# A change to a kernel

A Trainium2 kernel in Tile. Each change is traced through the code before it is run; then its result is given, and at the end why.

## The inputs

From the reference program:

~~~python
D_MODEL = 1024
BATCH = 1
SEQ = 256
DEPTH = 2
D_MIX = D_MODEL
D_LRU = 3 * D_MODEL // 8
D_RET = 3 * D_MODEL // 8
D_SSM = D_MIX - D_LRU - D_RET
LRU_HEADS = 6
LRU_BLOCK = D_LRU // LRU_HEADS
CONV_WIDTH = 4
LRU_C = 8.0
RET_HEADS = 6
RET_HEAD_DIM = D_RET // RET_HEADS
RET_CHUNK = 128
ROPE_BASE = 10000.0
SSM_GROUP = 16
SSM_GROUPS = D_SSM // SSM_GROUP
SSM_STATE = 64
D_FF = ((8 * D_MODEL // 3 + 255) // 256) * 256
N_IN = 2 * D_LRU + 4 * D_RET + D_SSM
SPLITS = (D_LRU, 2 * D_LRU, 2 * D_LRU + D_RET, 2 * D_LRU + 2 * D_RET,
          2 * D_LRU + 3 * D_RET, 2 * D_LRU + 4 * D_RET)
N_MOD = 9
DEEPNORM_ALPHA = (2.0 * DEPTH) ** 0.25
DEEPNORM_BETA = (8.0 * DEPTH) ** -0.25
MACARON_HALF = 0.5
LN_EPS = 1e-5
kernel_name = "hymba_style_lru_retention_s5_macaron_deepnorm"
F32 = jnp.float32
~~~

The reference program's inputs, by name, type and shape:

~~~text
x: float32 [1, 256, 1024]
c: float32 [1, 1024]
positions: int32 [1, 256]
ada_w: float32 [2, 1024, 9216]
ada_b: float32 [2, 9216]
ln_g: float32 [2, 3, 1024]
ln_b: float32 [2, 3, 1024]
ffn1_w1: float32 [2, 1024, 2816]
ffn1_w3: float32 [2, 1024, 2816]
ffn1_w2: float32 [2, 2816, 1024]
mix_w_in: float32 [2, 1024, 2560]
conv_w: float32 [2, 4, 384]
conv_b: float32 [2, 384]
lru_wa: float32 [2, 6, 64, 64]
lru_ba: float32 [2, 384]
lru_wx: float32 [2, 6, 64, 64]
lru_bx: float32 [2, 384]
lru_lam: float32 [2, 384]
ret_gn_g: float32 [2, 384]
ret_gn_b: float32 [2, 384]
ssm_lam_re: float32 [2, 16, 64]
ssm_lam_im: float32 [2, 16, 64]
ssm_log_step: float32 [2, 16]
ssm_b_re: float32 [2, 16, 64, 16]
ssm_b_im: float32 [2, 16, 64, 16]
ssm_c_re: float32 [2, 16, 16, 64]
ssm_c_im: float32 [2, 16, 16, 64]
ssm_d: float32 [2, 256]
ssm_w_glu: float32 [2, 256, 256]
ssm_b_glu: float32 [2, 256]
mix_w_out: float32 [2, 1024, 1024]
ffn2_w1: float32 [2, 1024, 2816]
ffn2_w3: float32 [2, 1024, 2816]
ffn2_w2: float32 [2, 2816, 1024]
~~~

## The kernel

This version passes the check below. Parts that the changes do not touch are left out, as marked.

~~~python
import math
from contextlib import ExitStack
import concourse.bass as bass
import concourse.tile as tile
from concourse import mybir
from concourse._compat import with_exitstack
F32 = mybir.dt.float32
F32R = mybir.dt.float32r
I32 = mybir.dt.int32
AF = mybir.ActivationFunctionType
ALU = mybir.AluOpType
PSUM = bass.MemoryType.PSUM
L, D, T, FF = 2, 1024, 256, 2816
KD = D // 128
H, DH, CH = 6, 64, 128
ALPHA = (2.0 * L) ** 0.25
EPS = 1e-5
MAGIC = 1.5 * 2.0 ** 23
TWO_PI = 2.0 * math.pi
PI_IN = 3.1415925
C_ID, C_MASK, C_QD, C_KD, C_INV, C_END = 0, 128, 896, 1280, 1286, 1318
R_LNG, R_LNB, R_CW, R_CB, R_BA, R_BX, R_LAM = 0, 24, 48, 60, 63, 66, 69
R_SD, R_BG, R_LR, R_LI, R_LS, R_C = 72, 74, 76, 84, 96, 104
def _cw_parts():
    import numpy as np
    parts, rest = [], TWO_PI
    for _ in range(3):
        m, e = math.frexp(rest)
        p = math.floor(m * 2 ** 11) / 2 ** 11 * 2.0 ** e
        parts.append(p)
        rest -= p
    parts.append(float(np.float32(rest)))
    return parts
CW = _cw_parts()
def _consts():
    import numpy as np
    c = np.zeros((128, C_END), np.float32)
    c[:, C_ID:C_ID + 128] = np.eye(128, dtype=np.float32)
    lg = np.log1p(-np.exp2(-5.0 - np.arange(H)))
    i = np.arange(CH, dtype=np.float64)
    diff = i[None, :] - i[:, None]
    m = np.where(diff[:, None, :] >= 0, np.exp(lg[None, :, None] * np.maximum(diff, 0)[:, None, :]), 0.0)
    c[:, C_MASK:C_QD] = (m[:, [0, 2, 4, 1, 3, 5]] * DH ** -0.5).reshape(128, H * CH)
    qd = np.exp(lg[:, None] * (i + 1.0)[None, :])
    for h in range(H):
        c[(h % 2) * 64:(h % 2) * 64 + 64, C_QD + (h // 2) * 128:C_QD + (h // 2) * 128 + 128] = qd[h]
    c[:, C_KD:C_INV] = (np.exp(lg[None, :] * (CH - 1 - i)[:, None]) * DH ** -0.5)
    half = DH // 2
    c[:, C_INV:C_END] = (10000.0 ** (-(np.arange(half, dtype=np.float32) / np.float32(half)).astype(np.float64)))[None, :]
    return c
HB = 4
RB = 3
@with_exitstack
def trunk_kernel(ctx: ExitStack, tc: tile.TileContext, a: dict, cst: bass.AP, out: bass.AP):
    nc = tc.nc
    V, S, G, PE, SP = nc.vector, nc.scalar, nc.gpsimd, nc.tensor, nc.sync
    cp = ctx.enter_context(tc.tile_pool(name="cp", bufs=1))
    wp = ctx.enter_context(tc.tile_pool(name="wp", bufs=HB))
    s4 = ctx.enter_context(tc.tile_pool(name="s4", bufs=13))
    s2 = ctx.enter_context(tc.tile_pool(name="s2", bufs=12))
    sm = ctx.enter_context(tc.tile_pool(name="sm", bufs=8))
    pr = ctx.enter_context(tc.tile_pool(name="pr", bufs=4, space=PSUM))
    py = ctx.enter_context(tc.tile_pool(name="py", bufs=2, space=PSUM))
    dp = ctx.enter_context(tc.tile_pool(name="dp", bufs=1, space=bass.MemoryType.DRAM))
    def t4(shape, name, dt=F32):
        return s4.tile(shape, dt, tag="s4", name=name)
    def t2(shape, name, dt=F32):
        return s2.tile(shape, dt, tag="s2", name=name)
    def small(shape, name):
        return sm.tile(shape, F32, tag="sm", name=name)
    def tiny(shape, name):
        return sm.tile(shape, F32, tag="ti", name=name, bufs=10)
    def bank(name):
        return pr.tile([128, 512], F32, tag="r", name=name)
    def acc2(name):
        return py.tile([128, 1024], F32, tag="y", name=name)
    cs = cp.tile([128, C_END], F32, name="cs")
    ident = cs[:, C_ID:C_ID + 128]
    cond = cp.tile([128, KD], F32, name="cond")
    ones = cp.tile([128, 1], F32, name="ones")
    mhalf = cp.tile([128, 6], F32, name="mhalf")
    PT = cp.tile([128, L, 128], F32, name="PT")
    abT = cp.tile([128, L, 72], F32, name="abT")
    x_res = cp.tile([128, 2, D], F32, name="x_res")
    xTh = cp.tile([128, 2, KD, 128], F32R, name="xTh")
    xTl = cp.tile([128, 2, KD, 128], F32R, name="xTl")
    modFM = cp.tile([128, L, 12, KD], F32, name="modFM")
    SB = cp.tile([128, L, 3, 2, KD], F32, name="SB")
    rc = cp.tile([128, 2, 32], F32, name="rc")
    rs = cp.tile([128, 2, 2, 32], F32, name="rs")
    sp8 = cp.tile([128, 2, L, 3], F32, name="sp8")
    ssmq = cp.tile([128, L, 8, 3], F32, name="ssmq")
    cs8 = cp.tile([128, 2, L, 8, 8], F32, name="cs8")
    gates = cp.tile([128, 2, 3, 128], F32, name="gates")
    glu = cp.tile([128, 2, 256], F32, name="glu")
    gn = cp.tile([128, 2, 384], F32, name="gn")
    BT = cp.tile([128, 2, 2, 128], F32, name="BT")
    CT = cp.tile([128, 3, 8, 2, 16], F32, name="CT")
    gtd = {}
    def fm(l, row, n):
        return PT[:, l, row:row + n]
    def reduce_2pi(x, shape, nm, stages=2):
        k = small(shape, nm + "k")
        for st in range(stages):
            u = 4096.0 if (stages == 2 and st == 0) else 1.0
            V.tensor_scalar(k, x, 1.0 / (TWO_PI * u), MAGIC, op0=ALU.mult, op1=ALU.add)
            V.tensor_scalar(k, k, MAGIC, None, op0=ALU.subtract)
            for p in CW:
                V.scalar_tensor_tensor(out=x, in0=k, scalar=-p * u, in1=x, op0=ALU.mult, op1=ALU.add)
        V.tensor_scalar(x, x, PI_IN, -PI_IN, op0=ALU.min, op1=ALU.max)
    def cos_arg(dst, x):
        V.tensor_scalar(dst, x, -1.0, None, op0=ALU.mult)
        V.tensor_tensor(dst, dst, x, op=ALU.min)
        V.tensor_scalar(dst, dst, math.pi / 2, None, op0=ALU.add)
    class Piece:
        def __init__(self, shape, src, nm, lo_eng):
            raw = wp.tile([128, 2048], F32, tag="raw", name=nm, bufs=RB)
            n = shape[0] * shape[1]
            SP.dma_start(raw[:, :n].rearrange("p (k f) -> p k f", k=shape[0]), src)
            hi = wp.tile([128, 2048], F32R, tag="wh", name=nm + "h")
            lo = wp.tile([128, 2048], F32R, tag="wl", name=nm + "l")
            S.copy(hi[:, :n], raw[:, :n])
            lo_eng.tensor_tensor(lo[:, :n], raw[:, :n], hi[:, :n].bitcast(F32), op=ALU.subtract)
            self.hi = hi[:, :n].rearrange("p (k f) -> p k f", k=shape[0])
            self.lo = lo[:, :n].rearrange("p (k f) -> p k f", k=shape[0])
    descs = []
    def add_desc(shape, src, nm, eng=None):
        descs.append((shape, src, nm, eng or V))
    def rows_k(w, r0, r1, c0, c1):
        return w[r0:r1, c0:c1].rearrange("(k p) f -> p k f", p=128)
    def ffn_descs(l, s):
        w1, w3, w2 = [a[f"ffn{1 if s == 0 else 2}_{n}"][l] for n in ("w1", "w3", "w2")]
        for c in range(5):
            for w, nm in ((w1, "w1"), (w3, "w3")):
                for h in range(2):
                    add_desc([4, 512], rows_k(w, h * 512, h * 512 + 512, 512 * c, 512 * c + 512), f"{nm}{l}{s}{c}{h}",
                             G if (c == 0 and nm == "w3") else None)
            if c:
                for i in range(2):
                    r0 = 512 * (c - 1) + 256 * i
                    add_desc([2, 1024], rows_k(w2, r0, r0 + 256, 0, D), f"w2{l}{s}{c - 1}{i}")
        for w, nm in ((w1, "w1"), (w3, "w3")):
            add_desc([8, 256], rows_k(w, 0, D, 2560, FF), f"{nm}{l}{s}5")
        for i in range(3):
            r0 = 2048 + 256 * i
            add_desc([2, 1024], rows_k(w2, r0, r0 + 256, 0, D), f"w2{l}{s}4{i}")
    OUT_ORDER = [(0, 1), (6, 7), (2, 3), (4, 5)]
    def mixer_descs(l):
        win, wout = a["mix_w_in"][l], a["mix_w_out"][l]
        def cols(c0, nm, eng=None):
            add_desc([8, 256], rows_k(win, 0, D, c0, c0 + 256), f"{nm}{l}", eng)
        for i in range(3):
            cols(768 + 256 * i, f"wq{i}", G if i == 2 else None)
        cols(2304, "wus")
        for i in range(3):
# ... lines 156 to 158 left out
        for k0, k1 in OUT_ORDER:
            add_desc([2, 1024], rows_k(wout, k0 * 128, k1 * 128 + 128, 0, D), f"wo{l}{k0}")
    for l in range(L):
        ffn_descs(l, 0)
# ... lines 163 to 166 left out
    def pump():
        while st["live"] < HB and st["next"] < len(descs):
            ready.append(Piece(*descs[st["next"]]))
            st["next"] += 1
            st["live"] += 1
    def take():
        if not ready:
            pump()
        return ready.pop(0)
    def release(n=1):
        st["live"] -= n
    evq, postq, finq, bgq = [], [], [], []
    rate = [0.0, 0.0]
    def run(q):
        items, q[:] = list(q), []
        for f in items:
            f()
    def set_bg(items, slots):
        bgq.extend(items)
        rate[0] = len(bgq) / slots
        rate[1] = 0.0
    def slot():
        run(evq)
        pump()
        rate[1] += rate[0]
        while rate[1] >= 1.0 and bgq:
            bgq.pop(0)()
            rate[1] -= 1.0
    def flush_bg():
        while bgq:
            bgq.pop(0)()
    def mm3(o, lh, ll, rh, rl, start, stop):
        PE.matmul(o, lh, rh, start=start, stop=False)
        PE.matmul(o, lh, rl, start=False, stop=False)
        PE.matmul(o, ll, rh, start=False, stop=stop)
    def ada_vec(l, j, fast=False):
        box = {}
        def item(q):
            if q == 0:
                box["a"] = t4([128, D], f"ada{l}_{j}")
            acc = box["a"]
            for k in range(2):
                kk = 2 * q + k
                raw = t4([128, D], f"adaw{l}_{j}_{kk}")
                SP.dma_start(raw, a["ada_w"][l, kk * 128:(kk + 1) * 128, j * D:(j + 1) * D])
                if kk == 0:
                    V.tensor_scalar(acc, raw, cond[:, 0:1], None, op0=ALU.mult)
                else:
                    V.scalar_tensor_tensor(out=acc, in0=raw, scalar=cond[:, kk:kk + 1], in1=acc,
                                           op0=ALU.mult, op1=ALU.add)
            if q == 3:
                if fast:
                    fin()
                else:
                    finq.append(fin)
        def fin():
            aa = box["a"]
            ps = bank(f"adas{l}_{j}")
            for k in range(KD):
                PE.matmul(ps[:, k:k + 1], aa[:, k * 128:(k + 1) * 128], ones)
            V.tensor_tensor(modFM[:, l, j, :], ps[:, 0:KD], abT[:, l, 8 * j:8 * j + 8], op=ALU.add)
            if j % 3 == 2:
                finq.append(gate_row)
        def gate_row():
            pt = bank(f"gtt{l}_{j}")
            PE.transpose(pt[0:32, 0:128], modFM[:, l, j:j + 4, :].rearrange("p j k -> p (j k)"), ident)
            row = small([32, 128], f"gtr{l}_{j}")
            S.mul(row, pt[0:32, 0:128], 1.0 if j == 5 else 0.5)
            gtd[l, j // 3] = dp.tile([D], F32, name=f"gtd{l}_{j}")
            SP.dma_start(gtd[l, j // 3].rearrange("(k p) -> k p", p=128), row[0:8, :])
        return [lambda q=q: item(q) for q in range(4)]
    def ln_of(l, s):
        return (l, s - 1) if s else ((l - 1, 2) if l else None)
    def make_SB(l, s):
        sh, sc = modFM[:, l, 3 * s, :], modFM[:, l, 3 * s + 1, :]
        So, Bo = SB[:, l, s, 0, :], SB[:, l, s, 1, :]
        V.tensor_scalar(So, sc, 1.0, None, op0=ALU.add)
        prev = ln_of(l, s)
        if prev is None:
            V.tensor_copy(Bo, sh)
        else:
            pl, ps = prev
            V.tensor_tensor(Bo, So, fm(pl, R_LNB + 8 * ps, 8), op=ALU.mult)
            V.tensor_tensor(Bo, Bo, sh, op=ALU.add)
            V.tensor_tensor(So, So, fm(pl, R_LNG + 8 * ps, 8), op=ALU.mult)
    def to_features(l, s, t):
        pss, ms = [], []
        for h in range(2):
            ps = bank(f"xt{l}{s}{t}{h}")
            for k in range(4):
                kk = 4 * h + k
                PE.transpose(ps[:, k * 128:(k + 1) * 128], x_res[:, t, kk * 128:(kk + 1) * 128], ident)
            pss.append(ps)
            ms.append(t2([128, 4, 128], f"m{l}{s}{t}{h}"))
        for h in range(2):
            for k in range(4):
                kk = 4 * h + k
                Sk, Bk = SB[:, l, s, 0, kk:kk + 1], SB[:, l, s, 1, kk:kk + 1]
                src = pss[h][:, k * 128:(k + 1) * 128]
                if h == 0:
                    V.tensor_scalar(ms[h][:, k, :], src, Sk, Bk, op0=ALU.mult, op1=ALU.add)
                else:
                    S.activation(ms[h][:, k, :], src, AF.Identity, bias=Bk, scale=Sk)
            hi = xTh[:, t, 4 * h:4 * h + 4, :]
            if h == 0:
                V.tensor_copy(hi, ms[h])
            else:
                S.copy(hi, ms[h])
            V.tensor_tensor(xTl[:, t, 4 * h:4 * h + 4, :], ms[h], hi.bitcast(F32), op=ALU.subtract)
    def bcast_row(src, nm):
        b = t4([128, D], nm)
        SP.dma_start(b, src.rearrange("(o f) -> o f", o=1).to_broadcast([128, D]))
        return b
    class End:
        def __init__(self, l, s, nxt):
            self.l, self.s, self.nxt = l, s, nxt
            self.gt = bcast_row(gtd[l, s], f"gt{l}{s}")
            self.g = bcast_row(a["ln_g"][l, s], f"lng{l}{s}")
            self.b = bcast_row(a["ln_b"][l, s], f"lnb{l}{s}")
        def norm(self, t, y):
            l, s = self.l, self.s
            xr = x_res[:, t, :]
            tm = t4([128, D], f"tm{l}{s}{t}")
            st_ = tiny([128, 2, 6], f"st{l}{s}{t}")
            V.tensor_tensor(tm, y, self.gt, op=ALU.mult)
# ... lines 292 to 302 left out
            S.activation(xr[:, 512:1024], xr[:, 512:1024], AF.Identity, bias=nm, scale=rstd)
            if self.nxt is None:
                for h in range(2):
                    hs = slice(h * 512, (h + 1) * 512)
                    V.tensor_tensor(xr[:, hs], xr[:, hs], self.g[:, hs], op=ALU.mult)
                    V.tensor_tensor(xr[:, hs], xr[:, hs], self.b[:, hs], op=ALU.add)
                    SP.dma_start(out[0, t * 128:(t + 1) * 128, hs], xr[:, hs])
        def features(self, t):
            if self.nxt is None:
                return
            to_features(*self.nxt, t)
            xr = x_res[:, t, :]
            G.tensor_tensor(xr, xr, self.g, op=ALU.mult)
            G.tensor_tensor(xr, xr, self.b, op=ALU.add)
    def ffn(l, s, nxt, xT1, late):
        widths = [512] * 5 + [256]
        y = [acc2(f"y{l}{s}{t}") for t in range(2)]
        h1, h3, sl, gT = {}, {}, {}, {}
        def up(ps, t, p, ks, n):
            for k in ks:
                kk = k % p.hi.shape[1]
                mm3(ps[:, :n], xTh[:, t, k, :], xTl[:, t, k, :], p.hi[:, kk, :], p.lo[:, kk, :], k == 0, k == KD - 1)
        def silu(c, t):
            n = widths[c]
            sl[t] = t2([128, 512], f"sl{l}{s}{c}{t}")
            S.activation(sl[t][:, :n], h1[t][:, :n], AF.Silu)
        def gate(c, t):
            n = widths[c]
            g = sl[t]
            V.tensor_tensor(g[:, :n], h3[t][:, :n], g[:, :n], op=ALU.mult)
            postq.append(lambda: trans(c, t, g))
        def trans(c, t, g):
            n = widths[c]
            ps = bank(f"gp{l}{s}{c}{t}")
            for k in range(n // 128):
                PE.transpose(ps[:, k * 128:(k + 1) * 128], g[:, k * 128:(k + 1) * 128], ident)
            def evac():
                gh = t2([128, 512], f"gh{l}{s}{c}{t}", F32R)
                gl = t2([128, 512], f"gl{l}{s}{c}{t}", F32R)
                S.copy(gh[:, :n], ps[:, :n])
                V.tensor_tensor(gl[:, :n], ps[:, :n], gh[:, :n].bitcast(F32), op=ALU.subtract)
                gT[c, t] = (gh, gl)
            evq.append(evac)
        def down(c, t, p, i):
            gh, gl = gT[c, t]
            for kk in range(2):
                k = 2 * i + kk
                ks = slice(k * 128, (k + 1) * 128)
                for h in range(2):
                    hs = slice(h * 512, (h + 1) * 512)
                    mm3(y[t][:, hs], gh[:, ks], gl[:, ks], p.hi[:, kk, hs], p.lo[:, kk, hs],
                        c == 0 and k == 0, c == 5 and k == 1)
        slot()
        p = [take() for _ in range(4)]
        for t in range(2):
# ... lines 358 to 364 left out
            if t:
                release()
            else:
                xT1()
            evq.append(lambda t=t: silu(0, t))
            run(postq)
            slot()
            h3[t] = bank(f"h3{l}{s}0{t}")
# ... lines 373 to 378 left out
            evq.append(lambda t=t: gate(0, t))
            run(postq)
        for c in range(1, 5):
            n = widths[c]
            for hh, nm in ((h1, "h1"), (h3, "h3")):
                for half in range(2):
# ... lines 385 to 391 left out
                    release()
                    run(postq)
                for t in range(2):
                    evq.append(lambda t=t, c=c, f=(silu if hh is h1 else gate): f(c, t))
            for i in range(2):
                slot()
# ... lines 398 to 400 left out
                release()
                run(postq)
                if i == 1:
                    run(finq)
            if c == 3:
                late()
                run(finq)
                end = End(l, s, nxt)
        slot()
        p = [take(), take()]
        for t in range(2):
# ... lines 412 to 416 left out
            up(h3[t], t, p[1], range(8), 256)
            run(postq)
            evq.append(lambda t=t: (silu(5, t), gate(5, t)))
            if t:
# ... lines 421 to 423 left out
        down(4, 0, q[0], 0)
        run(postq)
        run(evq)
        down(4, 0, q[1], 1)
        pump()
# ... lines 429 to 441 left out
        end.norm(1, y[1])
        return lambda: end.features(1)
    def rotary_tables():
        posi = tiny([128, 2, 1], "posi_f")
        posi = sm.tile([128, 2, 1], I32, tag="posi", name="posi", bufs=1)
        SP.dma_start(posi, a["positions"].rearrange("b (t p o) -> p (b t) o", p=128, o=1))
        posf = tiny([128, 2], "posf")
        V.tensor_copy(posf, posi[:, :, 0])
# ... lines 450 to 476 left out
    def ssm_steps():
        lr, li = PT[:, :, R_LR:R_LR + 8], PT[:, :, R_LI:R_LI + 8]
        sh = [128, L, 8]
        mag, er, ei = ssmq[:, :, :, 0], ssmq[:, :, :, 1], ssmq[:, :, :, 2]
        def angles():
            dt, x, thv = tiny(sh, "sdt"), tiny(sh, "sx"), small(sh, "sth")
            S.activation(dt, PT[:, :, R_LS:R_LS + 8], AF.Exp)
            V.tensor_tensor(x, lr, dt, op=ALU.mult)
            S.activation(mag, x, AF.Exp)
            V.tensor_tensor(thv, li, dt, op=ALU.mult)
            reduce_2pi(thv, sh, "sth")
            an = small([128, L, 8, 8], "san")
            for n in range(8):
                V.tensor_scalar(an[:, :, :, n], thv, float(2 ** n), None, op0=ALU.mult)
            av = an.rearrange("p l j n -> p (l j n)")
            reduce_2pi(av, [128, L * 64], "san", stages=1)
            cav = small([128, L * 64], "sca")
            cos_arg(cav, av)
            S.activation(cs8[:, 0].rearrange("p l j n -> p (l j n)"), cav, AF.Sin)
            S.activation(cs8[:, 1].rearrange("p l j n -> p (l j n)"), av, AF.Sin)
        def steps():
            zr, zi, den, d2 = [tiny(sh, f"sz{i}") for i in range(4)]
            V.tensor_tensor(zr, mag, cs8[:, 0, :, :, 0], op=ALU.mult)
            V.tensor_tensor(zi, mag, cs8[:, 1, :, :, 0], op=ALU.mult)
            V.tensor_scalar(zr, zr, 1.0, None, op0=ALU.subtract)
            V.tensor_tensor(den, lr, lr, op=ALU.mult)
            V.tensor_tensor(d2, li, li, op=ALU.mult)
            V.tensor_tensor(den, den, d2, op=ALU.add)
            V.reciprocal(den, den)
            V.tensor_tensor(er, zr, lr, op=ALU.mult)
            V.tensor_tensor(d2, zi, li, op=ALU.mult)
            V.tensor_tensor(er, er, d2, op=ALU.add)
            V.tensor_tensor(er, er, den, op=ALU.mult)
            V.tensor_tensor(ei, zi, lr, op=ALU.mult)
            V.tensor_tensor(d2, zr, li, op=ALU.mult)
            V.tensor_tensor(ei, ei, d2, op=ALU.subtract)
            V.tensor_tensor(ei, ei, den, op=ALU.mult)
        return [angles, steps]
    class MixParams:
        pass
    def mix_params(l, P):
        box = {}
        def load():
            G.memset(gates, 0.0)
            for w, nm in enumerate(("lru_wa", "lru_wx")):
                for par in range(2):
                    SP.dma_start(gates[par * 64:par * 64 + 64, w, :, par * 64:par * 64 + 64],
                                 a[nm][l].rearrange("(j g) i o -> i j g o", g=2)[:, :, par, :])
            SP.dma_start(glu, a["ssm_w_glu"][l].rearrange("(k p) f -> p k f", p=128))
            for i, nm in enumerate(("ret_gn_g", "ret_gn_b")):
                SP.dma_start(gn[:, i, :], a[nm][l].rearrange("(o f) -> o f", o=1).to_broadcast([128, 384]))
            ld = t4([128, 3, 256], f"ldp{l}")
            wk = t4([128, 4, 256], f"wkp{l}")
            box["b"] = ld[:, 0, :].rearrange("p (i j h) -> p i j h", i=2, h=16)
            for i, nm in enumerate(("ssm_b_re", "ssm_b_im")):
                SP.dma_start(box["b"][:, i], a[nm][l].rearrange("(j g) s h -> (g s) j h", g=2))
            box["c"] = []
            for i, nm in enumerate(("ssm_c_re", "ssm_c_im")):
                cn = ld[:, 1 + i, :].rearrange("p (u d s) -> p u d s", u=2, d=2)
                src = a[nm][l].rearrange("(u g) h s -> (g h) u s", u=2)
                for d in range(2):
                    SP.dma_start(cn[:, :, d, :], src)
                box["c"].append(cn)
            box["E"] = [wk[:, i, :].rearrange("p (j g h) -> p j g h", g=2, h=16) for i in range(2)]
# ... lines 541 to 544 left out
        def b_coef():
# ... lines 546 to 552 left out
            for par in range(2):
                ph = slice(par * 64, par * 64 + 64)
                V.tensor_tensor(box["E"][0][ph, :, par, :], pre[ph, 0], pim[ph, 1], op=ALU.subtract)
                V.tensor_tensor(box["E"][1][ph, :, par, :], pre[ph, 1], pim[ph, 0], op=ALU.add)
            finq.append(bc_trans)
        def bc_trans():
            for i in range(2):
# ... lines 560 to 564 left out
            for i in range(2):
                ps = bank(f"ctp{l}{i}")
                for u in range(2):
                    PE.transpose(ps[:, u * 128:(u + 1) * 128], box["c"][i][:, u].rearrange("p d s -> p (d s)"), ident)
                pv = ps[:, 0:256].rearrange("p (j g h) -> p j g h", g=2, h=16)
                for par in range(2):
                    ph = slice(par * 64, par * 64 + 64)
                    if i == 0:
                        S.copy(CT[ph, 0, :, par, :], pv[ph, :, par, :])
                        S.mul(CT[ph, 1, :, par, :], pv[ph, :, par, :], -1.0)
                    else:
                        S.mul(CT[ph, 2, :, par, :], pv[ph, :, par, :], -1.0)
        def tables():
            tcs = [t4([128, 8, 128], f"tc{l}"), t4([128, 8, 128], f"ts{l}")]
            G.memset(tcs[0][:, :, 0:1], 1.0)
            G.memset(tcs[1][:, :, 0:1], 0.0)
            for n in range(7):
                m = 2 ** n
                cb = cs8[:, 0, l, :, n:n + 1].to_broadcast([128, 8, m])
                sb = cs8[:, 1, l, :, n:n + 1].to_broadcast([128, 8, m])
                c0, s0 = tcs[0][:, :, 0:m], tcs[1][:, :, 0:m]
                w = t2([128, 8, 64], f"tw{l}{n}")[:, :, 0:m]
                c1, s1 = tcs[0][:, :, m:2 * m], tcs[1][:, :, m:2 * m]
                G.tensor_tensor(c1, c0, cb, op=ALU.mult)
                G.tensor_tensor(w, s0, sb, op=ALU.mult)
                G.tensor_tensor(c1, c1, w, op=ALU.subtract)
                G.tensor_tensor(s1, s0, cb, op=ALU.mult)
                G.tensor_tensor(w, c0, sb, op=ALU.mult)
                G.tensor_tensor(s1, s1, w, op=ALU.add)
            P.tcs = tcs
            mg = t4([128, 8, 128], f"mg{l}")
            G.tensor_copy(mg, ssmq[:, l, :, 0:1].to_broadcast([128, 8, 128]))
            G.memset(mg[:, :, 0:1], 0.0)
            P.mg = mg
            P.mag = ssmq[:, l, :, 0:1]
            P.e128 = (cs8[:, 0, l, :, 7:8], cs8[:, 1, l, :, 7:8])
        return [load, b_coef, tables]
    def mixer(l, P, nxt, xT1):
        qk = [t4([128, 12, 64], f"qk{l}{t}") for t in range(2)]
        zq = [None, None]
        def mm_t(o, t, p):
            for k in range(KD):
                mm3(o, xTh[:, t, k, :], xTl[:, t, k, :], p.hi[:, k, :], p.lo[:, k, :], k == 0, k == KD - 1)
        def mm_f(o, p, cc):
            w = slice(cc * 128, (cc + 1) * 128)
            for k in range(KD):
                mm3(o, p.hi[:, k, w], p.lo[:, k, w], xTh[:, :, k, :], xTl[:, :, k, :], k == 0, k == KD - 1)
        def rot(t, c):
            zc = zq[t][:, c * 384:c * 384 + 384].rearrange("p (h r i) -> p h r i", r=2, i=32)
            cb = rc[:, t, :].rearrange("p (a b i) -> p a b i", a=1, b=1).to_broadcast([128, 6, 2, 32])
            A = t2([128, 6, 2, 32], f"ra{l}{t}{c}")
            B = t2([128, 6, 2, 32], f"rb{l}{t}{c}")
            V.tensor_tensor(A, zc, cb, op=ALU.mult)
            for r in range(2):
                sb = rs[:, t, r, :].rearrange("p (a i) -> p a i", a=1).to_broadcast([128, 6, 32])
                V.tensor_tensor(B[:, :, r, :], zc[:, :, 1 - r, :], sb, op=ALU.mult)
            G.tensor_tensor(qk[t][:, 6 * c:6 * c + 6, :].rearrange("p h (r i) -> p h r i", r=2), A, B, op=ALU.add)
        slot()
        p = [take() for _ in range(3)]
        zq[0] = acc2(f"zq{l}0")
        for i in range(3):
            mm_t(zq[0][:, i * 256:(i + 1) * 256], 0, p[i])
            if i == 1:
                xT1()
        run(postq)
        us = t2([128, 2, 256], f"uss{l}")
        bu = bank(f"us{l}")
        pu = take()
        for cc in range(2):
            mm_f(bu[:, cc * 256:(cc + 1) * 256], pu, cc)
        release()
        S.copy(us.rearrange("p u t -> p (u t)"), bu)
# ... lines 637 to 639 left out
        zq[1] = acc2(f"zq{l}1")
        up = t4([128, 3, 259], f"up{l}")
        G.memset(up[:, :, 0:3], 0.0)
        gl = t4([128, 3, 256], f"glr{l}")
        uc = t4([128, 3, 256], f"uc{l}")
        tcv, tsv = P.tcs
        v = [[None] * 2 for i in range(2)]
        bl = [None] * 3
        def lru_in(i):
            bl[i] = bank(f"bl{l}{i}")
            p = take()
            for cc in range(2):
                mm_f(bl[i][:, cc * 256:(cc + 1) * 256], p, cc)
            release()
        def conv(j):
            S.activation(uc[:, j, :], up[:, j, 0:256], AF.Identity, bias=fm(l, R_CB + j, 1), scale=fm(l, R_CW + j, 1))
            for k in range(1, 4):
                V.scalar_tensor_tensor(out=uc[:, j, :], in0=up[:, j, k:k + 256], scalar=fm(l, R_CW + 3 * k + j, 1),
                                       in1=uc[:, j, :], op0=ALU.mult, op1=ALU.add)
        bb = [None] * 8
        def bu_mm(*js):
            for j in js:
                bb[j] = bank(f"bu{l}{j}")
                rr = slice(32 * (j % 4), 32 * (j % 4) + 32)
                for i in range(2):
                    PE.matmul(bb[j][:, i * 256:i * 256 + 256], BT[rr, i, j // 4, :], us[rr, j // 4, :])
        def bu_rot(*js):
            for j in js:
                u = j // 4
                if j % 4 == 0:
                    for i in range(2):
                        v[u][i] = t4([128, 2, 4, 128], f"v{l}{u}{i}")
                src = bb[j].rearrange("p (c t) -> p c t", c=4)
                p1 = t2([128, 4, 128], f"p1{l}{j}")
# ... lines 674 to 688 left out
                        V.tensor_tensor(y2, q, qe, op=ALU.mult)
                        V.tensor_tensor(y1, y1, y2, op=op)
                        V.tensor_tensor(y1, y1, P.mag[:, js], op=ALU.mult)
                        V.tensor_tensor(v[u][i][:, 1, :, 0:1], v[u][i][:, 1, :, 0:1], y1, op=ALU.add)
                for i in range(2):
                    vf = v[u][i][:, ch].rearrange("p j t -> p (j t)")
                    V.tensor_tensor_scan(vf, mg, vf, 0.0, op0=ALU.mult, op1=ALU.add)
        ybox = {}
        def y_part(u):
            if not ybox:
                ybox["y"] = bank(f"yssm{l}")
            yps = ybox["y"]
            js = slice(4 * u, 4 * u + 4)
            for ch in range(2):
                for n, (i, tab, ci) in enumerate(((0, tcv, 0), (1, tsv, 1), (0, tsv, 2), (1, tcv, 2))):
                    p = t2([128, 4, 128], f"pr{l}{ch}{u}{n}")
                    V.tensor_tensor(p, v[u][i][:, ch], tab[:, js, :], op=ALU.mult)
                    for jj in range(4):
                        PE.matmul(yps[32 * jj:32 * jj + 32, u * 256 + ch * 128:u * 256 + ch * 128 + 128],
                                  CT[:, ci, 4 * u + jj].rearrange("p g h -> p (g h)"), p[:, jj, :],
                                  start=(n == 0), stop=(n == 3))
        def zq1(i):
            mm_t(zq[1][:, i * 256:(i + 1) * 256], 1, p[i])
            release()
        zq1(0)
        bu_mm(0, 1)
        bu_rot(0, 1)
        slot()
        zq1(1)
        bu_mm(2, 3)
        bu_rot(2, 3)
        slot()
        zq1(2)
        lru_in(0)
        for c in range(2):
            rot(1, c)
        slot()
        S.copy(up[:, 0:2, 3:259], bl[0].rearrange("p (u t) -> p u t", u=2))
        bu_mm(4, 5)
        lru_in(1)
        scan(0)
        bu_rot(4, 5)
        for j in range(2):
            conv(j)
        bu_mm(6, 7)
        S.copy(up[:, 2, 3:259], bl[1][:, 0:256])
        slot()
        bu_rot(6, 7)
        conv(2)
        lru_in(2)
        slot()
        S.activation(gl[:, 0, :], bl[1][:, 256:512], AF.Gelu_apprx_tanh)
        S.activation(gl[:, 1:3, :], bl[2].rearrange("p (u t) -> p u t", u=2), AF.Gelu_apprx_tanh)
        qT, kT, pm, gs, gb, vv = {}, {}, {}, {}, {}, {}
        qTd = t2([128, 384], f"qTd{l}")
        def ret_T(t):
            for w_, dst, nm in ((0, qT, "qT"), (1, kT, "kT")):
                tp = bank(f"qkt{l}{t}{w_}")
                for i in range(3):
                    PE.transpose(tp[:, i * 128:(i + 1) * 128],
                                 qk[t][:, 6 * w_ + 2 * i:6 * w_ + 2 * i + 2, :].rearrange("p h d -> p (h d)"), ident)
                dst[t] = t2([128, 384], f"{nm}{l}{t}")
                S.copy(dst[t], tp[:, 0:384])
                if t == 1 and w_ == 0:
                    V.tensor_tensor(qTd, tp[:, 0:384], cs[:, C_QD:C_KD], op=ALU.mult)
        def ret_scores(t):
            sc = acc2(f"sc{l}{t}")
            for h in range(H):
                ph = slice((h % 2) * 64, (h % 2) * 64 + 64)
                hc = slice((h // 2) * 128, (h // 2) * 128 + 128)
                sc0 = (h % 2) * 512 + (h // 2) * 128
                PE.matmul(sc[:, sc0:sc0 + 128], kT[t][ph, hc], qT[t][ph, hc])
            pm[t] = t4([128, 2, 384], f"pm{l}{t}")
            for rr in range(2):
                V.tensor_tensor(pm[t][:, rr, :], sc[:, rr * 512:rr * 512 + 384],
                                cs[:, C_MASK + rr * 384:C_MASK + rr * 384 + 384], op=ALU.mult)
        r = t4([128, 3, 256], f"r{l}")
        iu = t4([128, 3, 256], f"iu{l}")
        rg = {}
        for j in range(3):
# ... lines 769 to 772 left out
            S.activation(iu[:, j, :], rg[j][:, 256:512], AF.Sigmoid, bias=fm(l, R_BX + j, 1))
        ret_T(0)
        scan(1)
        kd0 = t2([128, 6, 64], f"kd0{l}")
        V.tensor_tensor(kd0, qk[0][:, 6:12, :], cs[:, C_KD:C_INV].rearrange("p (h o) -> p h o", o=1)
                        .to_broadcast([128, 6, 64]), op=ALU.mult)
        za = [bank(f"za{l}{t}") for t in range(2)]
        p = take()
        for t in range(2):
            mm_t(za[t][:, 0:256], t, p)
        release()
        av = t4([128, 3, 256], f"av{l}")
        for j in range(3):
            S.activation(av[:, j, :], r[:, j, :], AF.Exp, scale=sp8[:, 1, l, j:j + 1])
            S.activation(r[:, j, :], r[:, j, :], AF.Tanh, scale=sp8[:, 0, l, j:j + 1])
        V.tensor_tensor(iu, iu, uc, op=ALU.mult)
        S.activation(uc, av, AF.Square)
        V.scalar_tensor_tensor(out=r, in0=uc, scalar=1.0, in1=r, op0=ALU.add, op1=ALU.mult)
        S.activation(r, r, AF.Sqrt)
        G.memset(av[:, :, 0:1], 0.0)
        ret_scores(0)
        ret_T(1)
        slot()
        p = take()
        for t in range(2):
            mm_t(za[t][:, 256:512], t, p)
        release()
        y_part(0)
        for t in range(2):
            vv[t] = t2([128, 384], f"vv{l}{t}")
            gs[t] = t2([128, 384], f"gs{l}{t}")
            S.copy(vv[t], za[t][:, 0:384])
            S.activation(gs[t][:, 0:128], za[t][:, 384:512], AF.Silu)
        ret_scores(1)
        V.tensor_tensor(iu, iu, r, op=ALU.mult)
        hs = r
        V.tensor_tensor_scan(hs.rearrange("p j t -> p (j t)"), av.rearrange("p j t -> p (j t)"),
                             iu.rearrange("p j t -> p (j t)"), 0.0, op0=ALU.mult, op1=ALU.add)
        V.tensor_tensor(hs, hs, gl, op=ALU.mult)
        def put(k0, nk, src, ts=range(2)):
            for t in ts:
                hi = xTh[:, t, k0:k0 + nk, :]
                sv = src[:, :, t * 128:(t + 1) * 128]
                S.copy(hi, sv)
                V.tensor_tensor(xTl[:, t, k0:k0 + nk, :], sv, hi.bitcast(F32), op=ALU.subtract)
        kv = t2([128, 3, 2, 64], f"kv{l}")
        G.memset(kv, 0.0)
        kvp = bank(f"kvp{l}")
        for i in range(3):
            PE.matmul(kvp[:, i * 128:(i + 1) * 128], kd0[:, 2 * i:2 * i + 2, :].rearrange("p h d -> p (h d)"),
                      vv[0][:, i * 128:(i + 1) * 128])
        kvv = kvp[:, 0:384].rearrange("p (i r e) -> p i r e", r=2, e=64)
        for rr in range(2):
            S.copy(kv[rr * 64:rr * 64 + 64, :, rr, :], kvv[rr * 64:rr * 64 + 64, :, rr, :])
        ov, dvs, vars_ = {}, {}, {}
        def ret_out(t):
            o = bank(f"o{l}{t}")
            if t == 1:
                for i in range(3):
                    PE.matmul(o[:, i * 128:(i + 1) * 128], qTd[:, i * 128:(i + 1) * 128],
                              kv[:, i].rearrange("p r e -> p (r e)"), start=(i == 0), stop=False)
            for h in range(H):
                hd = slice(h * 64, (h + 1) * 64)
                PE.matmul(o[:, hd], pm[t][:, h % 2, (h // 2) * 128:(h // 2) * 128 + 128], vv[t][:, hd],
                          start=(t == 0), stop=(t == 0 or h == H - 1))
            ov[t] = o[:, 0:384].rearrange("p (h d) -> p h d", d=64)
        def gn_a(t):
            mu = tiny([128, 6, 1], f"mu{l}{t}")
            V.tensor_reduce(mu, ov[t], axis=mybir.AxisListType.X, op=ALU.add)
# ... lines 842 to 851 left out
        def gn_b(t):
            dv, var = dvs[t], vars_[t]
            V.tensor_tensor(dv, dv, var.to_broadcast([128, 6, 64]), op=ALU.mult)
            dvf = dv.rearrange("p h d -> p (h d)")
            G.tensor_tensor(dvf, dvf, gn[:, 0, :], op=ALU.mult)
            G.tensor_tensor(dvf, dvf, gn[:, 1, :], op=ALU.add)
        def ret_put(t):
            dvf = dvs[t].rearrange("p h d -> p (h d)")
            tp = bank(f"yrt{l}{t}")
            for i in range(3):
                PE.transpose(tp[:, i * 128:(i + 1) * 128], dvf[:, i * 128:(i + 1) * 128], ident)
            hi = xTh[:, t, 3:6, :]
            tv = tp[:, 0:384].rearrange("p (k t) -> p k t", k=3)
            S.copy(hi, tv)
            V.tensor_tensor(xTl[:, t, 3:6, :], tv, hi.bitcast(F32), op=ALU.subtract)
        ret_out(0)
        gn_a(0)
        y_part(1)
        ys = t2([128, 2, 256], f"ys{l}")
        for u in range(2):
            V.scalar_tensor_tensor(out=ys[:, u, :], in0=us[:, u, :], scalar=fm(l, R_SD + u, 1),
                                   in1=ybox["y"][:, u * 256:(u + 1) * 256], op0=ALU.mult, op1=ALU.add)
        S.activation(ys, ys, AF.Gelu_apprx_tanh)
        ret_out(1)
        gn_b(0)
        slot()
        gn_a(1)
        gn_b(1)
        zb = [bank(f"zb{l}{t}") for t in range(2)]
        p = take()
        for t in range(2):
            mm_t(zb[t][:, 0:256], t, p)
        release()
        put(0, 3, hs)
        gps = bank(f"glups{l}")
        for o in range(2):
            for k in range(2):
                PE.matmul(gps[:, o * 256:(o + 1) * 256], glu[:, k, o * 128:(o + 1) * 128], ys[:, k, :],
                          start=(k == 0), stop=(k == 1))
        sg = t2([128, 2, 256], f"sg{l}")
        for o in range(2):
            S.activation(sg[:, o, :], gps[:, o * 256:(o + 1) * 256], AF.Sigmoid, bias=fm(l, R_BG + o, 1))
        V.tensor_tensor(sg, sg, ys, op=ALU.mult)
        for t in range(2):
            S.activation(gs[t][:, 128:384], zb[t][:, 0:256], AF.Silu)
            dvf = dvs[t].rearrange("p h d -> p (h d)")
            V.tensor_tensor(dvf, dvf, gs[t], op=ALU.mult)
        slot()
        put(6, 2, sg)
        run(finq)
        run(finq)
        end = End(l, 1, nxt)
        y = [acc2(f"ym{l}{t}") for t in range(2)]
        def outp(t, p, n, first, last):
            for i, k in enumerate(OUT_ORDER[n]):
                for h in range(2):
                    hs_ = slice(h * 512, (h + 1) * 512)
                    mm3(y[t][:, hs_], xTh[:, t, k, :], xTl[:, t, k, :], p.hi[:, i, hs_], p.lo[:, i, hs_],
                        first and i == 0, last and i == 1)
        p = take()
        for t in range(2):
            outp(t, p, 0, True, False)
            ret_put(t)
        release()
        slot()
        q = [take() for _ in range(3)]
        for i in range(3):
            outp(0, q[i], i + 1, False, i == 2)
        end.norm(0, y[0])
        for i in range(3):
            slot()
            outp(1, q[i], i + 1, False, i == 2)
            release()
            if i == 1:
                end.features(0)
        end.norm(1, y[1])
        return lambda: end.features(1)
    row_tiles = {}
    def param_loads(l):
        r = row_tiles[l, 0] = t4([128, 128], f"rows{l}")
        r2 = row_tiles[l, 1] = t4([128, 128], f"arows{l}")
        ls = row_tiles[l, 2] = tiny([128, 2, 1], f"ls{l}")
        G.memset(r, 0.0)
        G.memset(r2, 0.0)
        yield r2[0:72, :], a["ada_b"][l].rearrange("(k p) -> k p", p=128)
        yield r[R_LNG:R_LNG + 24, :], a["ln_g"][l].rearrange("s (k p) -> (s k) p", p=128)
# ... lines 938 to 945 left out
    def param_transposes():
        for l in range(L):
            r, r2, ls = [row_tiles[l, i] for i in range(3)]
            V.tensor_copy(r[R_LS:R_LS + 8, :].rearrange("j (g s) -> j g s", g=2),
                          ls[R_LS:R_LS + 8].to_broadcast([8, 2, 64]))
            pt = bank(f"pt{l}")
            PE.transpose(pt[:, 0:128], r, ident)
            PE.transpose(pt[:, 128:256], r2, ident)
            S.copy(PT[:, l, :], pt[:, 0:128])
            S.copy(abT[:, l, :], pt[:, 128:200])
    with tc.manual_schedule():
        cfm = tiny([128, KD, 1], "cfm")
        SP.dma_start(cfm, a["c"].rearrange("b (k p o) -> p (b k) o", p=128, o=1))
        SP.dma_start(cs, cst)
        G.memset(ones, 1.0)
        G.memset(mhalf, -0.5)
        G.memset(modFM, 0.0)
        cth = tiny([128, KD], "cth")
        S.activation(cth, cfm[:, :, 0], AF.Tanh, scale=0.5)
        V.scalar_tensor_tensor(out=cond, in0=cth, scalar=1.0, in1=cfm[:, :, 0], op0=ALU.add, op1=ALU.mult)
        V.tensor_scalar(cond, cond, 0.5, None, op0=ALU.mult)
        loads = [x for l in range(L) for x in param_loads(l)]
        items = ada_vec(0, 1, fast=True) + ada_vec(0, 0, fast=True)
        for n, it in enumerate(items):
            if n == 3:
                param_transposes()
            it()
            if n < 2:
                for dst, src in loads[n * 14:n * 14 + 14]:
                    SP.dma_start(dst, src)
            if n in (4, 5):
                t = n - 4
                SP.dma_start(x_res[:, t, :], a["x"][0, t * 128:(t + 1) * 128, :])
        make_SB(0, 0)
        to_features(0, 0, 0)
        Ps = [MixParams() for _ in range(L)]
        def ada(*mods):
            return [f for l, j in mods for f in ada_vec(l, j)]
        def ffn_late(*todo):
            def f():
                flush_bg()
                run(finq)
                run(finq)
                for x in todo:
                    make_SB(*x)
            return f
        nxt_feat = lambda: to_features(0, 0, 1)
        for l in range(L):
            mp = mix_params(l, Ps[l])
            if l == 0:
                bg = [rotary_tables, lru_params] + ssm_steps() + [mp[0]] + ada((0, 2), (0, 3)) + [mp[1], mp[2]] \
                    + ada((0, 4), (0, 6), (0, 7), (0, 5))
            else:
                bg = ada((1, 5), (1, 6), (1, 7), (1, 8))
                bg = mp[:1] + bg[:4] + mp[1:] + bg[4:]
            set_bg(bg, 20)
            nxt_feat = ffn(l, 0, (l, 1), nxt_feat, ffn_late((l, 1), (l, 2)))
            nxt_feat = mixer(l, Ps[l], (l, 2), nxt_feat)
            if l == 0:
                bg = ada((0, 8), (1, 0), (1, 1), (1, 2), (1, 3), (1, 4))
                todo = [(1, 0)]
            else:
                bg, todo = [], []
            set_bg(bg, 20)
            nxt_feat = ffn(l, 2, (l + 1, 0) if l + 1 < L else None, nxt_feat, ffn_late(*todo))
_INS = ['x', 'c', 'positions', 'ada_w', 'ada_b', 'ln_g', 'ln_b', 'ffn1_w1', 'ffn1_w3', 'ffn1_w2',
        'mix_w_in', 'conv_w', 'conv_b', 'lru_wa', 'lru_ba', 'lru_wx', 'lru_bx', 'lru_lam',
        'ret_gn_g', 'ret_gn_b', 'ssm_lam_re', 'ssm_lam_im', 'ssm_log_step', 'ssm_b_re', 'ssm_b_im',
        'ssm_c_re', 'ssm_c_im', 'ssm_d', 'ssm_w_glu', 'ssm_b_glu', 'mix_w_out',
        'ffn2_w1', 'ffn2_w3', 'ffn2_w2']
def kernel(**inputs):
    import numpy as np
    import concourse.bacc as bacc
    from concourse.bass_utils import run_bass_kernel_spmd
    nc = bacc.Bacc("TRN2", target_bir_lowering=False, num_devices=1, dynamic_dma_scratch_size=1024)
    arrays, aps = {}, {}
    for name in _INS:
        v = np.ascontiguousarray(inputs[name])
        arrays[f"in_{name}_dram"] = v
        aps[name] = nc.dram_tensor(f"in_{name}_dram", v.shape, mybir.dt.from_np(v.dtype), kind="ExternalInput").ap()
    c = _consts()
    arrays["in_cst_dram"] = c
    cst = nc.dram_tensor("in_cst_dram", c.shape, F32, kind="ExternalInput").ap()
    out = nc.dram_tensor("out_0_dram", (1, T, D), F32, kind="ExternalOutput").ap()
    with tile.TileContext(nc) as tc:
        trunk_kernel(tc, aps, cst, out)
    r = run_bass_kernel_spmd(nc, [arrays], core_ids=[0])
    return r.results[0]["out_0_dram"]
~~~

## The check

Each version is built for the chip and then run in the instruction-level simulator with its race detector on. The run must end, and the outputs must be finite and agree with the reference within bounds. A version can fail by a data race, a semaphore race, a deadlock, NaN or inf, wrong values, a read of memory that it has not written, or a refusal by the build. The simulator fills memory that was never written with NaN and refuses most reads of bytes that still belong to an earlier tile. Tile gives a tile its slot at its first write; tiles of one tag take their slots in the order in which the code first writes them, while other ready work may be reordered; a deadlock over slots is found when the kernel is built.

## Change 1, to the kernel above

~~~diff
--- before.py
+++ after.py
@@ -48,6 +48,7 @@
     half = DH // 2
     c[:, C_INV:C_END] = (10000.0 ** (-(np.arange(half, dtype=np.float32) / np.float32(half)).astype(np.float64)))[None, :]
     return c
+FFN_SLOTS, MIX_SLOTS = 26, 9
 HB = 4
 RB = 3
 @with_exitstack
@@ -199,16 +200,23 @@
         PE.matmul(o, lh, rh, start=start, stop=False)
         PE.matmul(o, lh, rl, start=False, stop=False)
         PE.matmul(o, ll, rh, start=False, stop=stop)
-    def ada_vec(l, j, fast=False):
+    def ada_vec(l, j, fast=False, ring=False):
         box = {}
         def item(q):
             if q == 0:
                 box["a"] = t4([128, D], f"ada{l}_{j}")
             acc = box["a"]
+            if ring:
+                rr = wp.tile([128, 2048], F32, tag="raw", name=f"adar{l}_{j}_{q}", bufs=RB)
+                rr = rr.rearrange("p (k f) -> p k f", k=2)
+                SP.dma_start(rr, rows_k(a["ada_w"][l], q * 256, q * 256 + 256, j * D, (j + 1) * D))
             for k in range(2):
                 kk = 2 * q + k
-                raw = t4([128, D], f"adaw{l}_{j}_{kk}")
-                SP.dma_start(raw, a["ada_w"][l, kk * 128:(kk + 1) * 128, j * D:(j + 1) * D])
+                if ring:
+                    raw = rr[:, k, :]
+                else:
+                    raw = t4([128, D], f"adaw{l}_{j}_{kk}")
+                    SP.dma_start(raw, a["ada_w"][l, kk * 128:(kk + 1) * 128, j * D:(j + 1) * D])
                 if kk == 0:
                     V.tensor_scalar(acc, raw, cond[:, 0:1], None, op0=ALU.mult)
                 else:
@@ -898,8 +906,10 @@
             V.tensor_tensor(dvf, dvf, gs[t], op=ALU.mult)
         slot()
         put(6, 2, sg)
+        flush_bg()
         run(finq)
         run(finq)
+        make_SB(l, 2)
         end = End(l, 1, nxt)
         y = [acc2(f"ym{l}{t}") for t in range(2)]
         def outp(t, p, n, first, last):
@@ -979,8 +989,8 @@
         make_SB(0, 0)
         to_features(0, 0, 0)
         Ps = [MixParams() for _ in range(L)]
-        def ada(*mods):
-            return [f for l, j in mods for f in ada_vec(l, j)]
+        def ada(*mods, ring=False):
+            return [f for l, j in mods for f in ada_vec(l, j, ring=ring)]
         def ffn_late(*todo):
             def f():
                 flush_bg()
@@ -994,19 +1004,24 @@
             mp = mix_params(l, Ps[l])
             if l == 0:
                 bg = [rotary_tables, lru_params] + ssm_steps() + [mp[0]] + ada((0, 2), (0, 3)) + [mp[1], mp[2]] \
-                    + ada((0, 4), (0, 6), (0, 7), (0, 5))
+                    + ada((0, 4), (0, 6))
             else:
-                bg = ada((1, 5), (1, 6), (1, 7), (1, 8))
+                bg = ada((1, 3), (1, 4), (1, 6), (1, 7))
                 bg = mp[:1] + bg[:4] + mp[1:] + bg[4:]
-            set_bg(bg, 20)
-            nxt_feat = ffn(l, 0, (l, 1), nxt_feat, ffn_late((l, 1), (l, 2)))
+            set_bg(bg, FFN_SLOTS)
+            nxt_feat = ffn(l, 0, (l, 1), nxt_feat, ffn_late((l, 1)))
+            if l == 0:
+                bg = ada((0, 7), (0, 5), ring=True)
+            else:
+                bg = ada((1, 5), ring=True)
+            set_bg(bg, MIX_SLOTS)
             nxt_feat = mixer(l, Ps[l], (l, 2), nxt_feat)
             if l == 0:
-                bg = ada((0, 8), (1, 0), (1, 1), (1, 2), (1, 3), (1, 4))
+                bg = ada((0, 8), (1, 0), (1, 1), (1, 2))
                 todo = [(1, 0)]
             else:
-                bg, todo = [], []
-            set_bg(bg, 20)
+                bg, todo = ada((1, 8)), []
+            set_bg(bg, FFN_SLOTS)
             nxt_feat = ffn(l, 2, (l + 1, 0) if l + 1 < L else None, nxt_feat, ffn_late(*todo))
 _INS = ['x', 'c', 'positions', 'ada_w', 'ada_b', 'ln_g', 'ln_b', 'ffn1_w1', 'ffn1_w3', 'ffn1_w2',
         'mix_w_in', 'conv_w', 'conv_b', 'lru_wa', 'lru_ba', 'lru_wx', 'lru_bx', 'lru_lam',
~~~

### Trace

1. Hunks in order.
- `FFN_SLOTS, MIX_SLOTS = 26, 9`: pacing constants.
- `ada_vec(..., ring=False)`: with `ring`, one [128, 2048] tile of tag `raw` (pool `wp`, RB = 3) takes both 128-row blocks by one DMA. `acc` remains a `t4` tile (tag `s4`, 13 slots).
- Mixer, after `put(6, 2, sg)`: `flush_bg()` before the two `run(finq)`, then `make_SB(l, 2)`.
- `ada(*mods, ring=False)` passes the flag on.
- Main loop: modulation vectors move between phases. The mixer gets (0,7),(0,5) for layer 0 and (1,5) for layer 1.

2. Is the ring view right? `rows_k(a["ada_w"][l], q*256, q*256+256, ...)` gives [128, 2, 1024], where k is row block 2q+k. `rr` is [128, 2, 1024], and `raw = rr[:, k, :]` pairs with `cond[:, kk:kk+1]` for kk = 2q+k. For q = 3 the rows are 768 to 1023. The operands are fp32 in SBUF on VectorE, as before. The index closes.

3. Can the `raw` ring block against `Piece`? A `Piece` reads its raw tile with `S.copy` and `lo_eng.tensor_tensor`, both issued in the constructor; a ring tile is read by two VectorE operations in the same item. No raw tile waits for a later phase for its last reader, so three slots turn over.

4. Is each vector ready before its reader?
- Layer 0 FFN1 makes j = 2,3,4,6. Late `make_SB(0,1)` reads 3 and 4; `End(0,0)` reads the gate from 2.
- The mixer makes 7 and 5. `flush_bg`, then a first `run(finq)` for both `fin`, then a second for `gate_row` of 5. `make_SB(0,2)` reads 6 and 7; `End(0,1)` reads `gtd[0,1]`.
- FFN2 makes (0,8),(1,0),(1,1),(1,2), for `End(0,2)`, `make_SB(1,0)` and later `End(1,0)`.
- Layer 1: 3,4,6,7 in FFN1, 5 in the mixer, 8 in FFN2. All are in time.
`to_features(l, 2, t)` runs only from `end.features`, after `make_SB(l, 2)`.

5. How long does a mixer `acc` live? At q = 3 it does `finq.append(fin)`, and `fin` reads `aa` in matmuls. Printed mixer code runs `finq` only after `put(6, 2, sg)`. So from its first item until near the mixer's end each `acc` holds one `s4` slot. The ring relieves the weight tiles only.

6. When do the layer 0 accumulators start? Rate = 8/9. Printed mixer slots: the first reaches 0.889, no pop; the second (after `bu_rot(0, 1)`) reaches 1.778 and pops (0,7) q0; the third, fourth and fifth pop q1 to q3; the sixth (after `lru_in(2)`) reaches 1.333 and pops (0,5) q0. The seventh comes after `ret_T(1)`. A slot in the unseen lines could only shift this earlier.

7. Count `s4` in layer 0's mixer, by code order.
- Start: `tcs[0]`, `tcs[1]`, `mg`, and the preceding End's `g`, `b`: 5. `xT1()` ends `g` and `b`: 3.
- `up`, and `qk[0]` (its rotation must precede `ret_T(0)`; its call is not printed): 5.
- `bu_rot(0, 1)`: `v[0][0]`, `v[0][1]`: 7.
- second slot: `ada0_7`: 8. `rot(1, c)`: `qk[1]`: 9.
- `bu_rot(4, 5)`: two more `v`: 11. `conv`: `uc`: 12.
- After `conv(2)`, `up` is dead: 11.
- sixth slot: `ada0_5`: 12. Gelu into `gl`: 13.
All 13 slots are now held: two tables, `mg`, two `qk`, four `v`, `uc`, `gl`, two accumulators.

8. Next come `r` and `iu`, both first written by ScalarE in the `rg` loop (four lines there are unseen; the printed one writes `iu`). Without the accumulators they would be the 12th and 13th, exactly fitting. Here they are the 14th and 15th. Which slots can come free?
- `mg`: last read in `scan(1)`, later in code but on VectorE, whose preceding printed work needs neither tile. So `r` can get that slot.
- `qk[0]`: read by the `kd0` multiply and by both halves of `ret_T(0)`.
- `uc`: read by `iu*uc`, after `iu`. Tables and `v`: needed through `y_part(1)`. `gl`: read after the LRU scan. `qk[1]`: read in `ret_T(1)`. Accumulators: end of the mixer.
So `iu` needs `qk[0]` first.

9. Can `qk[0]` finish while `iu` waits? `bank` has four slots. `rg[0..2]` take three; each is read by the `iu` activation, so all three are held. The first `qkt` tile takes the fourth; its evacuation is `S.copy(dst[t], ...)`, behind `iu` in ScalarE order. ScalarE is a strict FIFO, as the Trainium skill states. The second `qkt` tile, with the k transposes of `qk[0]`, then has no bank. The cycle: `iu` waits for `qk[0]`; `qk[0]` waits for the second transpose group; that waits for a bank; every bank waits for `iu` or for a copy behind it.

10. Does reordering escape? The body is under `tc.manual_schedule()`, which suggests written order. If the q and k copies were both moved ahead of `iu`, `qk[0]` would free and `iu` would fit. Then `av` is next with all 13 held again. `uc` waits for `Square(uc, av)`, so `qk[1]` or a `v` pair would have to be finished early too. An escape needs several such moves.

11. Layer 1 has one accumulator: `iu` takes `mg`'s slot after `scan(1)`, `av` takes `qk[0]`'s. `pm[0]` can take `uc`'s after the `Square` and the VectorE operation that reads it. That layer closes; layer 0 does not.

12. Weighing: values, ring and readiness all close. The accumulators (0,7) and (0,5), parked until `run(finq)`, push the 13-slot `s4` pool to 15 live tiles at `iu`, and the four PSUM banks close the loop. The build is expected to report a slot deadlock. The remaining doubt is how freely the scheduler reorders ScalarE's copies.

Verdict before the run: it deadlocks (chance of passing: 12 in 100).

### Result

The version deadlocked.

~~~text
DeadlockException: Deadlock detected!
Tile qkt001_2541 (needed by I-2542, InstMatmult from kernel.py::756) is waiting for a slot of tag 'r' of pool 'pr' (bufs=4); all of that tag's slots are held by qkt000_2535, rg00_2520, rg01_2525, rg02_2530.
Tile wo04_2956 (needed by I-2957, InstDMACopy from kernel.py::120) is waiting for a slot of tag 'raw' of pool 'wp' (bufs=3); all of that tag's slots are held by adar0_5_2_2656, wo02_2869, wo06_2650.
Tile iu0_2519 (needed by I-2524, InstActivation from kernel.py::781) is waiting for a slot of tag 's4' of pool 's4' (bufs=13); all of that tag's slots are held by ada0_5_2435, ada0_7_2111, glr0_2119, qk00_1935, qk01_1936, r0_2518, tc0_1105, ts0_1106, uc0_2120, v000_2151, v001_2152, v010_2400, v011_2401.
If the tiles on a line above must be live at the same time, raise bufs= for their tag or give some of them another tag.
  line 1045, in kernel: with tile.TileContext(nc) as tc:
~~~

## Trying a fix

Steps 5 to 9 found this: iu0_2519 waits for tag 's4' while ada0_7_2111 and ada0_5_2435 are parked until `run(finq)`, and qkt001_2541 closes the cycle over tag 'r'. A repair must retire ada0_7 before `iu`; running `finq` after the Gelus does so without SBUF.

~~~diff
--- before.py
+++ after.py
@@ -748,4 +748,5 @@
         S.activation(gl[:, 0, :], bl[1][:, 256:512], AF.Gelu_apprx_tanh)
         S.activation(gl[:, 1:3, :], bl[2].rearrange("p (u t) -> p u t", u=2), AF.Gelu_apprx_tanh)
+        run(finq)
         qT, kT, pm, gs, gb, vv = {}, {}, {}, {}, {}, {}
         qTd = t2([128, 384], f"qTd{l}")
~~~

All four items of (0,7) precede this point, and both long-held `bl` banks have just been read. Twelve slots stay live before `iu` with `r` taking the thirteenth, so `iu` can take the slot of `mg`, `av` that of `qk[0]` and `pm[0]` that of `uc`, as in layer 1. The fit has no spare slot at `av`, and a later phase may hide another slot fault, but the printed order closes. Chance of passing: 86 in 100.

The patched version passed the check.

The run confirms that both layers build and agree with the reference; the slot order forecast was not shown, and nothing ran on a chip. For the check, the patch cures the fault and keeps the ring and the moved vectors. Eight small matmuls now stand ahead of the `rg` work. "A repair must retire ada0_7 before `iu`" is too strong: starting (0, 5) later, or giving the accumulators a tag of their own where SBUF has room, would also free a slot.

## Why change 1 failed

The rule is arithmetic from the code and the message: in the written order that `tc.manual_schedule()` keeps, a tile whose last reader sits in a deferred queue holds its slot until that queue runs. Before the change no `ada_vec` item ran in the mixer, since `flush_bg()` and `run(finq)` in `ffn_late` had emptied both queues, so its peak of 13 `s4` tiles just fitted. The wait for tag `raw` in the message follows from the stop: the copy that reads `wo06` stands behind `iu` on ScalarE.

On a chip. The build stops while the instructions are being ordered, so no program exists and nothing reaches a chip.

The trace in hindsight. Steps 5 and 7 to 9 decided it. Two details were off.

Step 6 is false in "the second (after `bu_rot(0, 1)`) reaches 1.778 and pops (0,7) q0": `ada0_7_2111` precedes `glr0_2119` and `v000_2151`, so it was popped before `gl` was declared, likely at a slot in the unseen lines, as step 6 allowed. In step 7 "second slot: `ada0_7`: 8" then comes before the two `v`. The later pops, (0,7) q1 to q3 and (0,5) q0, each move one printed slot earlier, the last ahead of `conv(2)`, so the running counts 11 and 12 there become 13 and then 12; the final 13 holds.

Steps 8 and 10 leaned on unseen `rg` lines and a guess about `tc.manual_schedule()`. The result settles that no reordering escaped. Step 8's "Tables and `v`: needed through `y_part(1)`" is false for `v[0]`, whose two tiles are last read in `y_part(0)`; that call also comes after `iu`, so the conclusion stands. The 15 in step 12 counts `mg`, as code order does; the message shows `r` placed and `mg` gone, so `iu` is the fourteenth. The pass of the patched version agrees with step 11: a mixer with one parked accumulator closes.

To carry over. When background work moves into a phase under `tc.manual_schedule()`, count its accumulators as live until the queue holding their last reader runs, and add those that are live at that phase's peak to its count for the tag, together with the PSUM banks that block the tiles due to be freed.
